# A change to a kernel

A Trainium2 kernel in Tile. Each change is traced through the code before it is run; then its result is given, and at the end why.

## The inputs

From the reference program:

~~~python
D_MODEL = 1024
BATCH = 1
SEQ = 256
DEPTH = 2
CTX_LEN = 256
GRID_W = 64
D_FF = 2816
N_MOD = 9
ROPE_BASE = 10000.0
Q_BLOCK = 128
NEG_INF = -1e30
EPS = 1e-6
SUBLN_EPS = 1e-5
MLA_HEADS = 4
MLA_Q_RANK = 256
MLA_KV_RANK = 128
MLA_NOPE = 64
MLA_ROPE = 32
MLA_V = 64
MLA_SCALE = (MLA_NOPE + MLA_ROPE) ** -0.5
DIFF_HEADS = 4
DIFF_HEAD = 32
DIFF_V = 2 * DIFF_HEAD
DIFF_SCALE = DIFF_HEAD ** -0.5
NA_HEADS = 4
NA_HEAD = 64
NA_ROWS = 8
NA_COLS = 16
NA_SCALE = NA_HEAD ** -0.5
GQA_HEADS = 4
GQA_KV_HEADS = 2
GQA_HEAD = 64
WINDOW = 128
GQA_SCALE = GQA_HEAD ** -0.5
N_BRANCH = 4
BRANCH_W = 256
DIFF_QK_W = DIFF_HEADS * 2 * DIFF_HEAD
DIFF_V_W = DIFF_HEADS * DIFF_V
NA_W = NA_HEADS * NA_HEAD
GQA_Q_W = GQA_HEADS * GQA_HEAD
GQA_KV_W = GQA_KV_HEADS * GQA_HEAD
IN_SIZES = (MLA_Q_RANK, MLA_KV_RANK, MLA_ROPE,
            DIFF_QK_W, DIFF_QK_W, DIFF_V_W,
            NA_W, NA_W, NA_W,
            GQA_Q_W, GQA_KV_W, GQA_KV_W)
IN_COLS = 2464
~~~

The reference program's inputs, by name, type and shape:

~~~text
x: float32 [1, 256, 1024]
c: float32 [1, 1024]
ctx: float32 [1, 256, 1024]
c_ctx: float32 [1024]
w_ada: float32 [2, 1024, 9216]
b_ada: float32 [2, 9216]
norm_ffn1: float32 [2, 1024]
ffn1_w_gu: float32 [2, 1024, 5632]
ffn1_w_down: float32 [2, 2816, 1024]
norm_mix: float32 [2, 1024]
w_in: float32 [2, 1024, 2464]
mla_q_norm: float32 [2, 256]
mla_w_uq: float32 [2, 256, 384]
mla_kv_norm: float32 [2, 128]
mla_w_ukv: float32 [2, 128, 512]
diff_lam: float32 [2, 4, 32]
diff_subln: float32 [2, 64]
na_rpb: float32 [2, 4, 15, 31]
gqa_sink: float32 [2, 4]
w_branch: float32 [2, 4, 256, 1024]
w_gate: float32 [2, 4, 1024, 1024]
b_gate: float32 [2, 4, 1024]
w_out: float32 [2, 1024, 1024]
norm_ffn2: float32 [2, 1024]
ffn2_w_gu: float32 [2, 1024, 5632]
ffn2_w_down: float32 [2, 2816, 1024]
final_norm: float32 [1024]
~~~

## The kernel

This version passes the check below. Parts that the changes do not touch are left out, as marked.

~~~python
import math
from contextlib import ExitStack
import numpy as np
import concourse.bass as bass
import concourse.tile as tile
import concourse.bacc as bacc
from concourse import mybir
from concourse.masks import make_identity
F32 = mybir.dt.float32
F32R = mybir.dt.float32r
I32 = mybir.dt.int32
AF = mybir.ActivationFunctionType
ALU = mybir.AluOpType
AX = mybir.AxisListType
PSUM = bass.MemoryType.PSUM
P = 128
D = 1024
KD = D // P
S = 256
T = 512
FF = 2816
KF = FF // P
DEPTH = 2
NMOD = 9
EPS = 1e-6
SUB_EPS = 1e-5
NEG = -1e30
GRID_W = 64
# ... lines 29 to 40 stand in the diff
def body(nc, tc, es, a):
    pers = es.enter_context(tc.tile_pool(name="pers", bufs=1))
    wp = es.enter_context(tc.tile_pool(name="wp", bufs=5))
    up = es.enter_context(tc.tile_pool(name="up", bufs=8))
    tp = es.enter_context(tc.tile_pool(name="tp", bufs=2))
    psmm = es.enter_context(tc.tile_pool(name="psmm", bufs=4, space=PSUM))
    pss = es.enter_context(tc.tile_pool(name="pss", bufs=2, space=PSUM))
    pst = es.enter_context(tc.tile_pool(name="pst", bufs=1, space=PSUM))
    psa = es.enter_context(tc.tile_pool(name="psa", bufs=1, space=PSUM))
    ident = pers.tile([P, P], F32, name="ident")
    make_identity(nc, ident)
    ones = pers.tile([P, 1], F32, name="ones")
    nc.vector.memset(ones, 1.0)
    blk = pers.tile([P, 2], F32, name="blk")
    nc.vector.memset(blk, 0.0)
    nc.vector.memset(blk[0:64, 0:1], 1.0)
    nc.vector.memset(blk[64:128, 1:2], 1.0)
    par = pers.tile([P, PAR_N], F32, name="par")
    nc.sync.dma_start(par, a["par"])
    def part(name):
        o, shape = PAR[name]
        n = int(np.prod(shape))
        v = par[:, o:o + n]
        if len(shape) == 1:
# ... lines 65 to 83 stand in the diff
    nc.scalar.dma_start(dlam, a["dlam"])
    nlam = pers.tile([P, DEPTH], F32, name="nlam")
    for l in range(DEPTH):
        lam_init = 0.8 - 0.6 * math.exp(-0.3 * l)
        pr = tp.tile([P, 2, 32], F32, name="pr", tag="small64")
        d2 = dlam[:, l].rearrange("p (a b) d -> p a b d", b=2)
        nc.vector.tensor_mul(pr, d2[:, :, 0, :], d2[:, :, 1, :])
        sm = tp.tile([P, 2], F32, name="sm", tag="sm2")
        nc.vector.tensor_reduce(sm, pr, axis=AX.X, op=ALU.add)
# ... lines 93 to 96 left out
        nc.vector.tensor_scalar(nlam[:, l:l + 1], dd, -lam_init, None, op0=ALU.add)
    subl = pers.tile([P, DEPTH], F32, name="subl")
    for l in range(DEPTH):
        nc.vector.tensor_scalar(subl[:, l:l + 1], subg[:, l:l + 1], 1.0 - (0.8 - 0.6 * math.exp(-0.3 * l)), None, op0=ALU.mult)
    def weights(src, shape):
        n = shape[1] * shape[2]
        raw = wp.tile([P, 1024], F32, name="wraw", tag="wraw", bufs=3)
        rv = raw[:, :n].rearrange("p (k c) -> p k c", k=shape[1])
        nc.sync.dma_start(rv, src)
        hi = wp.tile([P, 1024], F32R, name="whi", tag="whi")
        lo = wp.tile([P, 1024], F32R, name="wlo", tag="wlo")
        nc.scalar.copy(hi[:, :n], raw[:, :n])
        nc.vector.tensor_sub(lo[:, :n], raw[:, :n], hi[:, :n])
        return (hi[:, :n].rearrange("p (k c) -> p k c", k=shape[1]),
                lo[:, :n].rearrange("p (k c) -> p k c", k=shape[1]))
    def mm3(ps, lw, rw, start, stop):
        (lh, ll), (rh, rl) = lw, rw
        nc.tensor.matmul(ps, lh, rh, start=start, stop=False)
        nc.tensor.matmul(ps, lh, rl, start=False, stop=False)
        nc.tensor.matmul(ps, ll, rh, start=False, stop=stop)
    def rsqrt_cols(ps, n, inv, eps):
        v = tp.tile([P, 8], F32, name="rv", tag="rv")
        nc.vector.tensor_scalar(v[:, :n], ps, inv, eps, op0=ALU.mult, op1=ALU.add)
        y = tp.tile([P, 8], F32, name="ry", tag="ry")
        q = tp.tile([P, 8], F32, name="rq", tag="rq")
        nc.vector.tensor_scalar(y[:, :n].bitcast(I32), v[:, :n].bitcast(I32), -0.5, 1597463007.0, op0=ALU.mult, op1=ALU.add)
        for _ in range(3):
            nc.vector.tensor_mul(q[:, :n], y[:, :n], y[:, :n])
# ... lines 125 to 143 stand in the diff
            self.n = {hv: 0 for hv in halves}
        def add(self, k, hv):
            if hv not in self.acc:
                return
            acc = self.acc[hv]
            src = h[k][:, hv[0]:hv[1]]
            if self.n[hv] == 0:
                nc.scalar.activation(acc, src, AF.Square)
            else:
                sq = tp.tile([P, S], F32, name="sq", tag="nt", bufs=3)
                nc.scalar.activation(sq, src, AF.Square)
                nc.vector.tensor_add(acc, acc, sq)
            self.n[hv] += 1
    def new_u():
# ... lines 158 to 206 stand in the diff
        m = mods[(l, i)]
        w = pool.tile([P, D], F32, name="wa", tag="wa", bufs=2)
        nc.sync.dma_start(w, a["wada"][(l * NMOD + i - 2) * KD + t])
        for v in range(2):
            junk = pool.tile([P, D], F32, name="junk", tag="junk", bufs=1)
            nc.vector.scalar_tensor_tensor(junk, w, 1.0, sbc[:, v], op0=ALU.mult, op1=ALU.mult, accum_out=m[:, t, v:v + 1])
    def ada_end(l, i):
        m = mods[(l, i)]
        nc.vector.tensor_add(m, m, bada[:, l, i].unsqueeze(2).to_broadcast([P, KD, 2]))
        if i in (1, 4, 7):
            g = gains[:, {1: 0, 4: 2, 7: 4}[i] + l].unsqueeze(2).to_broadcast([P, KD, 2])
            nc.vector.scalar_tensor_tensor(m, m, 1.0, g, op0=ALU.add, op1=ALU.mult)
        if i in (2, 8):
            nc.vector.tensor_scalar(m, m, 0.5, None, op0=ALU.mult)
    def ada_jobs(l, ids):
        return [(l, i, t) for i in ids for t in range(KD)]
# ... lines 223 to 233 stand in the diff
                    ada_end(l, i)
    def residual(k, ps, hv, off, gate):
        v = 0 if hv == LAT else 1
# ... lines 237 to 243 stand in the diff
            nc.scalar.activation(sg[:, :ntok], pg[:, :ntok], AF.Silu)
            af = fp.tile([P, T], F32, name="af", tag="af", bufs=3)
            nc.vector.tensor_mul(af[:, :ntok], sg[:, :ntok], pu[:, :ntok])
            ah = fp.tile([P, T], F32R, name="ah", tag="ah", bufs=10)
            al = fp.tile([P, T], F32R, name="al", tag="al", bufs=10)
            nc.scalar.copy(ah[:, :ntok], af[:, :ntok])
            nc.vector.tensor_sub(al[:, :ntok], af[:, :ntok], ah[:, :ntok])
# ... lines 251 to 256 stand in the diff
            j = j0
# ... lines 258 to 264 stand in the diff
                    act.append(activate(group[2 * e][1], group[2 * e + 1][1]))
                    jobs.run(2)
                j = 2
            for j in range(j, j1):
                g = pair(j)
                for w_, p_ in g:
                    for k in range(KD):
                        mm3(p_[:, :ntok], wk(w_, k), uk(u, k, 0, ntok), k == 0, k == KD - 1)
                act.append(activate(g[0][1], g[1][1]))
                jobs.run(2)
            nk = j1 - j0
            last = c == len(FF_CHUNKS) - 1
            skew = SKEW if last and len(halves) > 1 else 0
            def down(m, w_, lo, hi):
                ps = psmm.tile([P, 512], F32, name="pd", tag="mm")
                for k in range(nk):
                    mm3(ps[:, :hi - lo], wk(w_, k), (act[k][0][:, lo:hi], act[k][1][:, lo:hi]), k == 0, k == nk - 1)
                return ps
            for m in range(KD - skew):
                ps = down(m, weights(a[wd][l, m, :, j0:j1, :], [P, nk, P]), 0, ntok)
                for hv in halves:
                    residual(m, ps, hv, hv[0], gate)
                    if last:
                        nstats.add(m, hv)
                jobs.run(1)
            if last:
                tail = []
                for m in range(KD - skew, KD):
                    def f(hv, m=m, w_=weights(a[wd][l, m, :, j0:j1, :], [P, nk, P])):
                        residual(m, down(m, w_, *hv), hv, 0, gate)
                        nstats.add(m, hv)
                    tail.append(f)
                finish_phase(tail, nstats, halves, nxt)
# ... lines 298 to 304 stand in the diff
        def tile_(name, tag, bufs, dt=F32):
            return mp.tile([P, T], dt, name=name, tag=tag, bufs=bufs)
        def xt(name="x"):
            return tile_(name, "x", NX)
        def qk(name, dt=F32R):
            return tile_(name, "qk", NQK, dt)
        def mm_psum(name):
            return psmm.tile([P, 512], F32, name=name, tag="mm")
        def proj(tile_id, ntok):
            w_ = weights(a["win"][l, tile_id], [P, KD, P])
            ps = mm_psum("pj")
            for k in range(KD):
                mm3(ps[:, :ntok], wk(w_, k), uk(u, k, 0, ntok), k == 0, k == KD - 1)
            return ps
        def rotate(dst, src, which, rows=(0, P)):
            r0, r1 = rows
            tab = 0 if which == 32 else 2
            sh = tp.tile([P, S], F32, name="sh", tag="nt", bufs=3)
            nc.vector.stream_shuffle(sh[r0:r1], src[r0:r1, :S], SH32 if which == 32 else SH64)
            nc.vector.tensor_mul(sh[r0:r1], sh[r0:r1], rope[r0:r1, tab + 1])
            nc.vector.tensor_mul(dst[r0:r1, :S], src[r0:r1, :S], rope[r0:r1, tab])
            nc.vector.tensor_add(dst[r0:r1, :S], dst[r0:r1, :S], sh[r0:r1])
        def evac(ps, ntok, scale=None, which=0):
# ... lines 328 to 335 left out
        def vtok(src_list, width):
            pv = [mm_psum("pv") for _ in range(4)]
            k0 = 0
            for src, nk in src_list:
                w_ = weights(src, [P, nk, width])
                for kk in range(nk):
                    k = k0 + kk
                    for t in range(4):
                        mm3(pv[t][:, :width], uk(u, k, t * P, (t + 1) * P), wk(w_, kk), k == 0, k == KD - 1)
                k0 += nk
            return pv
# ... lines 347 to 350 left out
        def gate_part(i, part):
            sg = mp.tile([P, 2, T], F32, name="sig", tag="sig", bufs=2)
            for e in range(2):
                m = part * 2 + e
                w_ = weights(a["wgate"][l, i, m], [P, KD, P])
                ps = mm_psum("pgt")
                for k in range(KD):
                    mm3(ps[:, :nq], wk(w_, k), uk(u, k, 0, nq), k == 0, k == KD - 1)
                nc.vector.tensor_scalar(sg[:, e, :nq], ps[:, :nq], bgate[:, l, i, m:m + 1], None, op0=ALU.add)
            nc.scalar.activation(sg[:, :, :nq], sg[:, :, :nq], AF.Sigmoid)
            sigs[(i, part)] = sg
        def merge_part(i, part):
            y, sg = ys[i], sigs.pop((i, part))
            if part % 2 == 0:
                wbs[i] = weights(a["wbr"][l, i, part // 2], [P, 2, 512])
            wb = wbs[i]
            for e in range(2):
                m = part * 2 + e
                ps = mm_psum("pbr")
                c0 = (m % 4) * P
                for k in range(2):
                    mm3(ps[:, :nq], (wb[0][:, k, c0:c0 + P], wb[1][:, k, c0:c0 + P]), (y[k][0][:, :nq], y[k][1][:, :nq]), k == 0, k == 1)
                if i == 0:
                    nc.vector.tensor_mul(merged[:, m, :nq], ps[:, :nq], sg[:, e, :nq])
                else:
                    nc.vector.tensor_mul(sg[:, e, :nq], ps[:, :nq], sg[:, e, :nq])
# ... lines 377 to 404 stand in the diff
            wq = weights(a["wuq"][l], [P, 2, 384])
            for hd in range(4):
                if hd % 2 == 0:
                    pk = mm_psum("pk")
                    mm3(pk, (wkv[0][:, 0, hd * 64:hd * 64 + P], wkv[1][:, 0, hd * 64:hd * 64 + P]), ckn, True, True)
                kt_ = qk("mk", F32)
                r0 = (hd % 2) * 64
                nc.vector.tensor_copy(kt_[0:64], pk[r0:r0 + 64])
                nc.scalar.copy(kt_[64:96], kr[64:96])
                pq = mm_psum("pq")
                for k in range(2):
                    mm3(pq[:96, :nq], (wq[0][:, k, hd * 96:(hd + 1) * 96], wq[1][:, k, hd * 96:(hd + 1) * 96]), (cqn[k][0][:, :nq], cqn[k][1][:, :nq]), k == 0, k == 1)
                qt_ = qk("mq", F32)
                nc.scalar.activation(qt_[:96, :nq], pq[:96, :nq], AF.Copy, scale=MLA_SCALE)
                rotate(qt_, qt_, 32, (64, 96))
                Q["A", hd], K["A", hd] = [qt_[:96]], [kt_[:96]]
# ... lines 421 to 427 left out
        def diff_proj(p, is_q):
            ntok = nq if is_q else T
            x = evac(proj((DQ if is_q else DK) + p, ntok), ntok, DIFF_SCALE if is_q else None, 32)
            xh, xl = tile_("xh", "xs", 4, F32R), tile_("xl", "xs", 4, F32R)
            nc.scalar.copy(xh[:, :ntok], x[:, :ntok])
            nc.vector.tensor_sub(xl[:, :ntok], x[:, :ntok], xh[:, :ntok])
            DX[p, is_q] = (xh, xl)
        def diff_stack(hd):
            for n in range(2):
                r = (hd % 2) * 64 + n * 32
                for is_q, which in ((False, (0, 1, 0)), (True, (0, 0, 1))):
                    ntok = nq if is_q else T
                    t_ = qk("ds")
                    for b, w_ in enumerate(which):
                        nc.gpsimd.dma_start(t_[b * 32:(b + 1) * 32, :ntok], DX[hd // 2, is_q][w_][r:r + 32, :ntok])
# ... lines 443 to 451 stand in the diff
            if scale is not None:
                nc.scalar.activation(t_[r0:r0 + 64, :nq], src[r0:r0 + 64, :nq], AF.Copy, scale=scale)
                nc.vector.scalar_tensor_tensor(t_[r1:r1 + 64, :nq], src[r0:r0 + 64, :nq], scale, t_[r0:r0 + 64, :nq], op0=ALU.mult, op1=ALU.subtract)
            else:
                nc.scalar.copy(t_[r0:r0 + 64, :nq], src[r0:r0 + 64, :nq])
                nc.vector.tensor_sub(t_[r1:r1 + 64, :nq], src[r0:r0 + 64, :nq], t_[r0:r0 + 64, :nq])
            return [t_, t_]
        def stack_k(src, r0):
            kh, kl = qk("kh"), qk("kl")
            r1 = 64 - r0
            nc.scalar.copy(kh[r0:r0 + 64], src[r0:r0 + 64])
            nc.vector.tensor_sub(kl[r0:r0 + 64], src[r0:r0 + 64], kh[r0:r0 + 64])
            for t_ in (kh, kl):
                nc.gpsimd.dma_start(t_[r1:r1 + 64], t_[r0:r0 + 64])
# ... lines 466 to 490 left out
        bias = {}
        def na_bias(hd):
            b_ = mp.tile([P, 2, S], F32, name="nab", tag="nab", bufs=1)
# ... lines 494 to 502 left out
        class Unit:
            def __init__(self, br, hd, hv, qt):
                self.br, self.hd, self.hv, self.qt = br, hd, hv, qt
                self.k0 = 0 if hv == LAT else S
                self.nkey = T - self.k0
            def score(self):
# ... lines 509 to 511 left out
                for n in range(2 if br == "B" else 1):
# ... lines 513 to 515 left out
                    qs, ks = Q[key], K[key]
# ... lines 517 to 550 left out
            def turn(self):
                kt = self.nkey // P
                tps = pst.tile([P, 4, P], F32, name="tps", tag="t")
# ... lines 554 to 558 left out
        def values(units):
# ... lines 560 to 563 left out
            for b in range(kt):
                for un in units:
                    nc.tensor.matmul(av[un.qt * 64:(un.qt + 1) * 64], V[br](u0.k0 // P + b, hd), un.pT[:, b], start=b == 0, stop=b == kt - 1)
            if hd % 2 == 0 and hv == LAT:
                yf[br] = xt("yf")
            r0 = (hd % 2) * 64
            for un in units:
                nc.vector.tensor_copy(yf[br][r0:r0 + 64, hv[0] + un.qt * P:hv[0] + (un.qt + 1) * P], av[un.qt * 64:(un.qt + 1) * 64])
        def finish_pair(br, p):
            y = yf.pop(br)
# ... lines 574 to 595 stand in the diff
        def M(i, p):
# ... lines 597 to 605 stand in the diff
            "B3": [lambda: na_proj(0), G(1, 0)],
            "C0": [M(1, 0), lambda: na_proj(1), lambda: na_bias(1)],
            "C1": [G(1, 1), M(1, 1), lambda: na_bias(2)],
            "C2": [G(1, 2), M(1, 2), lambda: na_bias(3)],
            "C3": [G(1, 3), M(1, 3), g_k, lambda: g_q(0)],
            "D0": [G(2, 0), M(2, 0), lambda: g_q(1)],
            "D1": [G(2, 1), M(2, 1)],
            "D2": [G(2, 2), M(2, 2)],
            "D3": [G(2, 3), M(2, 3), G(3, 0)],
        }
        units = [Unit(br, hd, hv, qt) for br in "ABCD" for hd in range(4) for hv in qh for qt in range(2)]
        per = 2 * len(qh)
        units[0].score()
        for n, un in enumerate(units):
# ... lines 620 to 664 left out
        tail = []
        for m in range(KD - skew, KD):
            def f(hv, m=m, w_=weights(a["wout"][l, m], [P, KD, P])):
                residual(m, out_mm(w_, *hv), hv, 0, gate)
                nstats.add(m, hv)
            tail.append(f)
        finish_phase(tail, nstats, qh, nxt)
        return nstats
    both = (LAT, CTX)
    stats = Stats(both)
    for k in range(KD):
        for hv in both:
            stats.add(k, hv)
    def first_opening(stats, nrm, pair, fp):
        st = fp.tile([P, KD, 32], F32, name="st", tag="st", bufs=1)
        nc.vector.memset(st, 0.0)
        nc.scalar.activation(st[:, :, 0:2], cpart, AF.Silu)
        A, B = nrm.A, nrm.B
        group = []
# ... lines 684 to 690 stand in the diff
                nc.sync.dma_start(w, a["wada0"][f, :, 2 * n:2 * n + 2])
                for z in range(2):
# ... lines 693 to 701 stand in the diff
            for i in range(2):
                nc.tensor.matmul(pb[:, 2 * i:2 * i + 2], ev[:, i * P:(i + 1) * P], sel, start=True, stop=True)
# ... lines 704 to 718 stand in the diff
    nrm = norm(0, 1)
# ... lines 720 to 726 stand in the diff
                    return [(weights(a["wgu1"][0, j, e], [P, KD, P]), psmm.tile([P, 512], F32, name="pgu", tag="mm")) for e in range(2)]
                def opening(stats=stats, nrm=nrm, fp=fp):
# ... lines 729 to 761 stand in the diff
    f = {k: np.asarray(v) for k, v in i.items()}
    o = {}
    z = np.zeros
    def kmaj(w, ncol):
        *lead, K, C = w.shape
        n = len(lead)
        w = w.reshape(*lead, K // P, P, C // ncol, ncol)
        return w.transpose(*range(n), n + 2, n + 1, n, n + 3)
    o["hT"] = np.concatenate([f["x"][0], f["ctx"][0]], 0).T.reshape(KD, P, T)
    o["cc"] = np.broadcast_to(np.stack([f["c"][0], f["c_ctx"]])[None], (P, 2, D))
    o["wada"] = f["w_ada"].transpose(0, 2, 1).reshape(DEPTH * NMOD * KD, P, D)[2 * KD:]
    o["wada0"] = f["w_ada"][0, :, :2 * D].reshape(KD, P, 2, KD, P).transpose(3, 1, 0, 2, 4).reshape(KD, P, KD, 2 * P)
    o["bada"] = f["b_ada"].reshape(DEPTH, NMOD, KD, P).transpose(3, 0, 1, 2)
    o["gains"] = np.concatenate([f["norm_ffn1"], f["norm_mix"], f["norm_ffn2"]], 0).reshape(6, KD, P).transpose(2, 0, 1)
    o["gfin"] = f["final_norm"].reshape(KD, P).T
    for n in "12":
        w = f[f"ffn{n}_w_gu"].reshape(DEPTH, D, 2, FF).transpose(0, 2, 1, 3)
        o["wgu" + n] = kmaj(w, P).transpose(0, 2, 1, 3, 4, 5)
# ... lines 780 to 786 stand in the diff
    o["wukv"] = kv.transpose(0, 1, 3, 2, 4).reshape(DEPTH, P, 1, 512)
    o["qng"] = f["mla_q_norm"].reshape(DEPTH, 2, P).transpose(2, 0, 1)
    o["kvg"] = f["mla_kv_norm"].reshape(DEPTH, 1, P).transpose(2, 0, 1)
    o["subg"] = np.concatenate([f["diff_subln"]] * 2, 1).T
    o["dlam"] = np.broadcast_to(f["diff_lam"][None], (P, DEPTH, 4, 32))
    o["sink"] = np.broadcast_to(f["gqa_sink"][None], (P, DEPTH, 4))
    o["rpb"] = np.pad(f["na_rpb"], ((0, 0), (0, 0), (0, 0), (48, 48)))
    wb = f["w_branch"].reshape(DEPTH, 4, 4, 64, D)
    wb = np.concatenate([wb[:, :3], wb[:, 3:][:, :, [0, 2, 1, 3]]], 1).reshape(DEPTH, 4, 256, D)
    o["wbr"] = kmaj(wb, 512)
    o["wgate"] = kmaj(f["w_gate"], P)
    o["bgate"] = f["b_gate"].reshape(DEPTH, 4, KD, P).transpose(3, 0, 1, 2)
    o["wout"] = kmaj(f["w_out"], P)
    t = np.arange(S)
    pos = np.stack([t // GRID_W, t % GRID_W]).astype(np.float32)
    def tables(dim):
        half = dim // 2
        fr = np.power(np.float32(10000.0), -np.arange(0, half, 2, dtype=np.float32) / np.float32(half)).astype(np.float32)
        c, s = z((P, S), np.float32), z((P, S), np.float32)
        for p in range(P):
            r = p % dim
            ax, w = r // half, r % half
            ang = pos[ax] * fr[w % (half // 2)]
            c[p] = np.cos(ang)
            s[p] = np.sin(ang) if w >= half // 2 else -np.sin(ang)
        return c, s
    o["rope"] = np.stack([*tables(32), *tables(64)], 1)
    q, k = np.arange(P)[:, None], np.arange(P)[None, :]
    o["gmask"] = np.stack([np.where(k <= q, 0.0, NEG), np.where(k >= q, 0.0, NEG)], 1).astype(np.float32)
    qc, kc = (np.arange(P) % GRID_W)[:, None], (np.arange(S) % GRID_W)[None, :]
    cs = np.clip(qc - 8, 0, GRID_W - 16)
# ... lines 818 to 826 stand in the diff
    aps = {}
    for n, v in arrays.items():
        aps[n] = nc.dram_tensor(n, v.shape, mybir.dt.from_np(v.dtype), kind="ExternalInput").ap()
    aps["out_0_dram"] = nc.dram_tensor("out_0_dram", (KD, P, S), F32, kind="ExternalOutput").ap()
    with tile.TileContext(nc) as tc, ExitStack() as es:
        body(nc, tc, es, aps)
    return nc
def kernel(**inputs):
# ... lines 835 to 838 left out
    o = np.asarray(r.results[0]["out_0_dram"])
    return np.ascontiguousarray(o.reshape(D, S).T).reshape(1, S, D)
~~~

## The check

Each version is built for the chip and then run in the instruction-level simulator with its race detector on. The run must end, and the outputs must be finite and agree with the reference within bounds. A version can fail by a data race, a semaphore race, a deadlock, NaN or inf, wrong values, a read of memory that it has not written, or a refusal by the build. The simulator fills memory that was never written with NaN and refuses most reads of bytes that still belong to an earlier tile. Tile gives a tile its slot at its first write; tiles of one tag take their slots in the order in which the code first writes them, while other ready work may be reordered; a deadlock over slots is found when the kernel is built.

## Change 1, to the kernel above

~~~diff
--- before.py
+++ after.py
@@ -29,12 +29,12 @@
 MLA_SCALE = (64 + 32) ** -0.5
 DIFF_SCALE = 32 ** -0.5
 Q8 = 64 ** -0.5
-WIN_TILES = [list(range(0, 128)), list(range(128, 256)), list(range(256, 384)), list(range(384, 416)) * 4,
+WIN_TILES = [list(range(0, 128)), list(range(128, 256)), list(range(256, 384)),
              list(range(416, 544)), list(range(544, 672)), list(range(672, 800)), list(range(800, 928)),
              list(range(1184, 1312)), list(range(1312, 1440)), list(range(1440, 1568)), list(range(1568, 1696)),
              list(range(1952, 2016)) + list(range(2080, 2144)), list(range(2016, 2080)) + list(range(2144, 2208)),
              list(range(2208, 2336))]
-CQ, CKV, KR, DQ, DK, NQ, NK, GQ, GK = 0, 2, 3, 4, 6, 8, 10, 12, 14
+CQ, CKV, DQ, DK, NQ, NK, GQ, GK = 0, 2, 3, 5, 7, 9, 11, 13
 FF_CHUNKS = [(0, 8), (8, 16), (16, 22)]
 LAT = (0, S)
 CTX = (S, T)
@@ -65,19 +65,17 @@
             return v
         names = "abcd"[:len(shape)]
         return v.rearrange(f"p ({' '.join(names)}) -> p {' '.join(names)}", **{c: d for c, d in zip(names, shape)})
-    cpart, gains, gfin, bada, bgate, qng, kvg, subg, sink = [part(n) for n in PAR]
+    cpart, gains, gfin, bada, bgate, qng, kvg, subg, sink, sel = [part(n) for n in PAR]
     h = []
     for k in range(KD):
         t = pers.tile([P, T], F32, name=f"h{k}")
         nc.scalar.dma_start(t, a["hT"][k])
         h.append(t)
     con = pers.tile([P, CON_N], F32, name="con")
-    nc.scalar.dma_start(con, a["con"])
     rope = con[:, 0:4 * S].rearrange("p (a b) -> p a b", a=4)
     gmask = con[:, 4 * S:5 * S].rearrange("p (a b) -> p a b", a=2)
     nmask = con[:, 5 * S:6 * S]
     rev = con[:, 6 * S:6 * S + P]
-    sel = con[:, 6 * S + P:6 * S + P + 2]
     nsink = pers.tile([P, DEPTH, 4], F32, name="nsink")
     nc.vector.tensor_scalar(nsink, sink, -1.0, None, op0=ALU.mult)
     dlam = tp.tile([P, DEPTH, 4, 32], F32, name="dlam", tag="nt", bufs=3)
@@ -125,19 +123,20 @@
             nc.vector.scalar_tensor_tensor(q[:, :n], q[:, :n], -0.5, v[:, :n], op0=ALU.mult, op1=ALU.mult)
             nc.vector.scalar_tensor_tensor(y[:, :n], q[:, :n], 1.5, y[:, :n], op0=ALU.add, op1=ALU.mult)
         return y
-    def rms(acc, ntok, dim, eps, heads=1):
-        nt = ntok // P
-        ps1 = pss.tile([P, 512], F32, name="ps1", tag="s")
-        for t in range(nt):
-            nc.tensor.matmul(ps1[:, t * heads:(t + 1) * heads], acc[:, t * P:(t + 1) * P], ones if heads == 1 else blk, start=True, stop=True)
-        y = rsqrt_cols(ps1[:, :nt * heads], nt * heads, 1.0 / dim, eps)
-        ps2 = pss.tile([P, 512], F32, name="ps2", tag="s")
-        for t in range(nt):
-            w = P // heads
+    def rms_cols(acc, ntok, dim, eps, heads=1):
+        n = ntok // P * heads
+        ps = pss.tile([P, 512], F32, name="ps1", tag="s")
+        for t in range(ntok // P):
+            nc.tensor.matmul(ps[:, t * heads:(t + 1) * heads], acc[:, t * P:(t + 1) * P], ones if heads == 1 else blk, start=True, stop=True)
+        return rsqrt_cols(ps[:, :n], n, 1.0 / dim, eps)
+    def rms_rows(y, ntok, heads=1):
+        ps = pss.tile([P, 512], F32, name="ps2", tag="s")
+        w = P // heads
+        for t in range(ntok // P):
             for e in range(heads):
                 c = t * heads + e
-                nc.tensor.matmul(ps2[e * w:(e + 1) * w, t * P:(t + 1) * P], y[:, c:c + 1].to_broadcast([P, w]), ident, start=True, stop=True)
-        return ps2
+                nc.tensor.matmul(ps[e * w:(e + 1) * w, t * P:(t + 1) * P], y[:, c:c + 1].to_broadcast([P, w]), ident, start=True, stop=True)
+        return ps
     class Stats:
         def __init__(self, halves):
             self.acc = {hv: tp.tile([P, S], F32, name="acc", tag=f"acc{hv[0]}", bufs=1) for hv in halves}
@@ -158,49 +157,70 @@
         return [(up.tile([P, T], F32R, name="uh", tag="uh"), up.tile([P, T], F32R, name="ul", tag="ul")) for _ in range(KD)]
     class Norm:
         def __init__(self, A, B):
-            self.A, self.B, self.u, self.ps, self.next = A, B, None, {}, {LAT: 0, CTX: 0}
-        def begin(self, stats, hv):
+            self.A, self.B, self.u, self.y, self.ps, self.next = A, B, None, {}, {}, {LAT: 0, CTX: 0}
+        def cols(self, stats, hv):
             if self.u is None:
                 self.u = new_u()
-            self.ps[hv] = rms(stats.acc[hv], S, D, EPS)
+            self.y[hv] = rms_cols(stats.acc[hv], S, D, EPS)
+        def rows(self, hv):
+            self.ps[hv] = rms_rows(self.y[hv], S)
         def step(self, hv, n=1):
             v = 0 if hv == LAT else 1
             for k in range(self.next[hv], min(KD, self.next[hv] + n)):
                 t = tp.tile([P, S], F32, name="nt", tag="nt", bufs=3)
                 nc.vector.tensor_mul(t, h[k][:, hv[0]:hv[1]], self.ps[hv][:, :S])
-                nc.vector.tensor_scalar(t, t, self.A[:, k, v:v + 1], self.B[:, k, v:v + 1], op0=ALU.mult, op1=ALU.add)
+                sc, sh = self.A[:, k, v:v + 1], self.B[:, k, v:v + 1]
+                if k % 2:
+                    nc.scalar.activation(t, t, AF.Identity, bias=sh, scale=sc)
+                else:
+                    nc.vector.tensor_scalar(t, t, sc, sh, op0=ALU.mult, op1=ALU.add)
                 uh, ul = self.u[k]
                 nc.scalar.copy(uh[:, hv[0]:hv[1]], t)
                 nc.vector.tensor_sub(ul[:, hv[0]:hv[1]], t, uh[:, hv[0]:hv[1]])
             self.next[hv] += n
+        def rest(self, stats, hv, between):
+            between[0]()
+            self.cols(stats, hv)
+            between[1]()
+            self.rows(hv)
+            self.step(hv, 2)
+            between[2]()
+            self.step(hv, 3)
+            between[3]()
+            self.step(hv, 3)
     def finish_phase(tail, stats, halves, nxt):
-        for z, hv in enumerate(halves):
-            for n, f in enumerate(tail):
-                f(hv)
-                if z and nxt is not None:
-                    nxt.step(halves[0], 2)
-            if nxt is not None:
-                nxt.begin(stats, hv)
-                if hv == halves[-1]:
-                    for x in halves:
-                        nxt.step(x, KD)
+        for f in tail:
+            f(halves[0])
+        if nxt is None:
+            return
+        if len(halves) == 1:
+            nxt.rest(stats, halves[0], [lambda: None] * 4)
+        else:
+            nxt.rest(stats, halves[0], [lambda f=f: f(halves[1]) for f in tail])
     def uk(u, k, lo, hi):
         return (u[k][0][:, lo:hi], u[k][1][:, lo:hi])
     def wk(w, k):
         return (w[0][:, k], w[1][:, k])
-    def first_products(u, halves, group):
-        for hv in halves:
-            for k in range(KD):
+    def first_products(nrm, stats, halves, group, between=None):
+        def part(hv, ks):
+            for k in ks:
                 for w_, p_, hs in group:
                     if hv in hs:
-                        mm3(p_[:, hv[0]:hv[1]], wk(w_, k), uk(u, k, *hv), k == 0, k == KD - 1)
+                        mm3(p_[:, hv[0]:hv[1]], wk(w_, k), uk(nrm.u, k, *hv), k == 0, k == KD - 1)
+        if len(halves) == 1:
+            part(halves[0], range(KD))
+            return
+        nrm.rest(stats, halves[1], [lambda ks=ks: part(halves[0], ks) for ks in (range(0, 3), range(3, 6), range(6, 7), range(7, 8))])
+        if between is not None:
+            between()
+        part(halves[1], range(KD))
     mods = {}
     for l in range(DEPTH):
         for i in range(NMOD):
             mods[(l, i)] = pers.tile([P, KD, 2], F32, name=f"mod{l}_{i}")
     def ada_prepare(pool):
         sbc = pool.tile([P, 2, D], F32, name="sbc", bufs=1)
-        nc.scalar.dma_start(sbc, a["cc"])
+        nc.sync.dma_start(sbc, a["cc"])
         nc.scalar.activation(sbc, sbc, AF.Silu)
         return sbc
     def ada_tile(l, i, t, pool, sbc):
@@ -223,11 +243,13 @@
     class Jobs:
         def __init__(self, todo, pool):
             self.todo, self.rate, self.due, self.pool = todo, len(todo) / 60, 0.0, pool
-            self.sbc = ada_prepare(pool) if todo else None
+            self.sbc = None
         def run(self, slots):
             self.due += slots * self.rate
             while self.todo and self.due >= 1:
                 self.due -= 1
+                if self.sbc is None:
+                    self.sbc = ada_prepare(self.pool)
                 l, i, t = self.todo.pop(0)
                 ada_tile(l, i, t, self.pool, self.sbc)
                 if t == KD - 1:
@@ -237,7 +259,7 @@
         nc.vector.scalar_tensor_tensor(h[k][:, hv[0]:hv[1]], ps[:, off:off + S], gate[:, k, v:v + 1], h[k][:, hv[0]:hv[1]],
                                        op0=ALU.mult, op1=ALU.add)
     SKEW = 4
-    def ffn(l, u, gate, wgu, wd, halves, nxt, jobs, fp, opening=None):
+    def ffn(l, nrm, stats, gate, wgu, wd, halves, nxt, jobs, fp, opening=None):
         ntok = S * len(halves)
         def activate(pg, pu):
             sg = fp.tile([P, T], F32, name="sg", tag="sg", bufs=2)
@@ -251,6 +273,7 @@
             return ah, al
         def pair(j):
             return [(weights(a[wgu][l, j, e], [P, KD, P]), psmm.tile([P, 512], F32, name="pgu", tag="mm")) for e in range(2)]
+        u = nrm.u
         nstats = Stats(halves)
         for c, (j0, j1) in enumerate(FF_CHUNKS):
             act = []
@@ -258,7 +281,7 @@
             if c == 0:
                 if opening is None:
                     group = pair(0) + pair(1)
-                    first_products(u, halves, [(w_, p_, halves) for w_, p_ in group])
+                    first_products(nrm, stats, halves, [(w_, p_, halves) for w_, p_ in group])
                 else:
                     group = opening()
                 for e in range(2):
@@ -298,7 +321,8 @@
         return nstats
     SH32 = list(range(8, 16)) + list(range(0, 8)) + list(range(24, 32)) + list(range(16, 24))
     SH64 = list(range(16, 32)) + list(range(0, 16))
-    def mix(l, u, gate, qh, nxt, mp):
+    def mix(l, nrm, stats, gate, qh, nxt, mp):
+        u = nrm.u
         nq = S * len(qh)
         lam_init = 0.8 - 0.6 * math.exp(-0.3 * l)
         both = (LAT, CTX)
@@ -377,28 +401,33 @@
                     nc.gpsimd.tensor_add(merged[:, m, :nq], merged[:, m, :nq], sg[:, e, :nq])
         Q, K, V = {}, {}, {}
         ML = {}
-        def latent_norm(pss_, ntok, g, dim):
-            cfs = []
-            acc = xt("cacc")
-            for n, ps in enumerate(pss_):
-                cf = xt("cf")
-                nc.scalar.copy(cf[:, :ntok], ps[:, :ntok])
-                if n == 0:
-                    nc.vector.tensor_mul(acc[:, :ntok], cf[:, :ntok], cf[:, :ntok])
-                else:
-                    sq = xt("csq")
-                    nc.vector.tensor_mul(sq[:, :ntok], cf[:, :ntok], cf[:, :ntok])
-                    nc.vector.tensor_add(acc[:, :ntok], acc[:, :ntok], sq[:, :ntok])
-                cfs.append(cf)
-            ps2 = rms(acc, ntok, dim, EPS)
-            out = []
-            for n, cf in enumerate(cfs):
-                nc.vector.scalar_tensor_tensor(cf[:, :ntok], ps2[:, :ntok], g[:, l, n:n + 1], cf[:, :ntok], op0=ALU.mult, op1=ALU.mult)
-                ch, cl = tile_("ch", "yh", NY, F32R), tile_("cl", "yl", NY, F32R)
-                nc.scalar.copy(ch[:, :ntok], cf[:, :ntok])
-                nc.vector.tensor_sub(cl[:, :ntok], cf[:, :ntok], ch[:, :ntok])
-                out.append((ch, cl))
-            return out
+        class LatentNorm:
+            def __init__(self, pss_, ntok, g, dim):
+                self.ntok, self.g = ntok, g
+                self.cfs = []
+                acc = xt("cacc")
+                for n, ps in enumerate(pss_):
+                    cf = qk("cf", F32)
+                    nc.scalar.copy(cf[:, :ntok], ps[:, :ntok])
+                    if n == 0:
+                        nc.scalar.activation(acc[:, :ntok], ps[:, :ntok], AF.Square)
+                    else:
+                        sq = xt("csq")
+                        nc.scalar.activation(sq[:, :ntok], ps[:, :ntok], AF.Square)
+                        nc.vector.tensor_add(acc[:, :ntok], acc[:, :ntok], sq[:, :ntok])
+                    self.cfs.append(cf)
+                self.y = rms_cols(acc, ntok, dim, EPS)
+            def out(self):
+                ntok = self.ntok
+                ps2 = rms_rows(self.y, ntok)
+                out = []
+                for n, cf in enumerate(self.cfs):
+                    nc.vector.scalar_tensor_tensor(cf[:, :ntok], ps2[:, :ntok], self.g[:, l, n:n + 1], cf[:, :ntok], op0=ALU.mult, op1=ALU.mult)
+                    ch, cl = tile_("ch", "yh", NY, F32R), tile_("cl", "yl", NY, F32R)
+                    nc.scalar.copy(ch[:, :ntok], cf[:, :ntok])
+                    nc.vector.tensor_sub(cl[:, :ntok], cf[:, :ntok], ch[:, :ntok])
+                    out.append((ch, cl))
+                return out
         def mla_up():
             ckn, cqn, kr = ML["ckn"], ML["cqn"], ML["kr"]
             wkv = weights(a["wukv"][l], [P, 1, 512])
@@ -443,9 +472,20 @@
                     (Q if is_q else K)["B", hd, n] = [t_[:96]]
         def diff_v():
             dv = mp.tile([P, 4, 256], F32, name="vt", tag="vt", bufs=2)
-            for t, ps in enumerate(vtok([(a["wdv"][l, b], 4) for b in range(2)], 256)):
+            krt = mp.tile([P, 4, 32], F32, name="krt", tag="nab", bufs=1)
+            for t, ps in enumerate(vtok([(a["wdv"][l, :, k0:k1], k1 - k0) for k0, k1 in ((0, 3), (3, 6), (6, 8))], 288)):
                 nc.scalar.copy(dv[:, t], ps[:, :256])
+                nc.scalar.copy(krt[:, t], ps[:, 256:288])
             V["B"] = lambda t, hd: dv[:, t, hd * 64:(hd + 1) * 64]
+            ML["krt"] = krt
+        def rotary_key():
+            tps = pst.tile([P, 4, P], F32, name="tps", tag="t")
+            for t in range(4):
+                nc.tensor.transpose(tps[0:32, t], ML["krt"][:, t], ident)
+            kr = xt("kr")
+            nc.vector.tensor_copy(kr[64:96], tps[0:32].rearrange("p a b -> p (a b)"))
+            rotate(kr, kr, 32, (64, 96))
+            ML["kr"] = kr
         def stack_q(src, r0, scale):
             t_ = qk("sq")
             r1 = 64 - r0
@@ -574,22 +614,27 @@
             if br == "B":
                 sq = xt("ysq")
                 nc.vector.tensor_mul(sq[:, :nq], y[:, :nq], y[:, :nq])
-                ps2 = rms(sq, nq, 64, SUB_EPS, heads=2)
+                ps2 = rms_rows(rms_cols(sq, nq, 64, SUB_EPS, heads=2), nq, heads=2)
                 nc.vector.scalar_tensor_tensor(y[:, :nq], ps2[:, :nq], subl[:, l:l + 1], y[:, :nq], op0=ALU.mult, op1=ALU.mult)
             yh, yl = tile_("yh", "yh", NY, F32R), tile_("yl", "yl", NY, F32R)
             nc.scalar.copy(yh[:, :nq], y[:, :nq])
             nc.vector.tensor_sub(yl[:, :nq], y[:, :nq], yh[:, :nq])
             ys.setdefault("ABCD".index(br), []).append((yh, yl))
-        opens = [(t_, weights(a["win"][l, t_], [P, KD, P]), mm_psum("pj")) for t_ in (CKV, CQ, CQ + 1, KR)]
-        first_products(u, both, [(w_, p_, qh if t_ in (CQ, CQ + 1) else both) for t_, w_, p_ in opens])
-        pckv, pcq0, pcq1, pkr = [o[2] for o in opens]
-        ML["ckn"] = latent_norm([pckv], T, kvg, 128)[0]
-        ML["cqn"] = latent_norm([pcq0, pcq1], nq, qng, 256)
-        kr = xt("kr")
-        nc.scalar.copy(kr[64:96], pkr[64:96])
-        rotate(kr, kr, 32, (64, 96))
-        ML["kr"] = kr
-        gate_part(0, 0)
+        opens = [(t_, weights(a["win"][l, t_], [P, KD, P]), mm_psum("pj")) for t_ in (CKV, CQ, CQ + 1)]
+        first_products(nrm, stats, both, [(w_, p_, qh if t_ != CKV else both) for t_, w_, p_ in opens],
+                       None if len(qh) > 1 else lambda: gate_part(0, 0))
+        pckv, pcq0, pcq1 = [o[2] for o in opens]
+        if len(qh) > 1:
+            n_kv, n_q = LatentNorm([pckv], T, kvg, 128), LatentNorm([pcq0, pcq1], nq, qng, 256)
+        else:
+            n_q, n_kv = LatentNorm([pcq0, pcq1], nq, qng, 256), LatentNorm([pckv], T, kvg, 128)
+        diff_v()
+        ML["ckn"] = n_kv.out()[0]
+        ML["cqn"] = n_q.out()
+        if len(qh) > 1:
+            gate_part(0, 0)
+        rotary_key()
+        gate_part(0, 1)
         mla_up()
         def G(i, p):
             return lambda: gate_part(i, p)
@@ -597,9 +642,9 @@
             return lambda: merge_part(i, p)
         fills = {
             "A0": [lambda: diff_proj(0, False), lambda: diff_proj(0, True)],
-            "A1": [diff_v, lambda: diff_stack(0)],
-            "A2": [lambda: diff_proj(1, False)],
-            "A3": [lambda: diff_proj(1, True), lambda: diff_stack(1), G(0, 1)],
+            "A1": [lambda: diff_proj(1, False), lambda: diff_stack(0)],
+            "A2": [lambda: diff_proj(1, True)],
+            "A3": [lambda: diff_stack(1), ],
             "B0": [M(0, 0), G(0, 2), M(0, 1), lambda: diff_stack(2)],
             "B1": [M(0, 2), G(0, 3), M(0, 3), lambda: diff_stack(3)],
             "B2": [ng_v, lambda: na_bias(0)],
@@ -684,7 +729,7 @@
         def products(f):
             for w_, p_ in group:
                 mm3(p_, wk(w_, f), uk(nrm.u, f, 0, T), f == 0, f == KD - 1)
-        for f in range(KD):
+        def ada(f):
             pa = pst.tile([P, 2 * P], F32, name="pa", tag="t")
             for n in range(4):
                 w = fp.tile([P, 2, 2 * P], F32, name="w0", tag="ah" if n % 2 else "al", bufs=10)
@@ -693,9 +738,6 @@
                     kk = 2 * n + z
                     g = kk % 4
                     nc.tensor.matmul(pa[g * 32:(g + 1) * 32], st[:, kk], w[:, z], start=kk < 4, stop=kk >= 4)
-            if f == 0:
-                for hv in both:
-                    nrm.begin(stats, hv)
             ev = fp.tile([P, 2 * P], F32, name="ev", tag="sg", bufs=2)
             nc.vector.tensor_copy(ev, pa)
             pb = psa.tile([P, 4], F32, name="pb", tag="av")
@@ -704,15 +746,23 @@
             nc.vector.tensor_scalar(B[:, f], pb[:, 0:2], bada[:, 0, 0, f:f + 1], None, op0=ALU.add)
             nc.vector.tensor_scalar(A[:, f], pb[:, 2:4], bada[:, 0, 1, f:f + 1], 1.0, op0=ALU.add, op1=ALU.add)
             nc.vector.tensor_scalar(A[:, f], A[:, f], gains[:, 0, f:f + 1], None, op0=ALU.mult)
+        for f in range(2):
+            ada(f)
+        for hv in both:
+            nrm.cols(stats, hv)
+        ada(2)
+        group += pair(0)
+        ada(3)
+        group += pair(1)
+        for hv in both:
+            nrm.rows(hv)
+        for f in range(KD):
             for hv in both:
                 nrm.step(hv)
-            if f in (1, 3):
-                group += pair(f // 2)
-            if f == 3:
-                for z in range(4):
-                    products(z)
-            elif f > 3:
-                products(f)
+            if f + 4 < KD:
+                ada(f + 4)
+            products(f)
+        nc.sync.dma_start(con, a["con"])
         return group
     def norm(l, i):
         return Norm(mods[(l, i)], mods[(l, i - 1)])
@@ -720,7 +770,7 @@
     for l in range(DEPTH):
         last = l == DEPTH - 1
         hs = (LAT,) if last else both
-        with tc.tile_pool(name=f"f1_{l}", bufs=1) as fp:
+        with tc.tile_pool(name=f"f1_{l}", bufs=1, reuse_waits="tile") as fp:
             jobs, opening = Jobs(ada_jobs(0, range(2, NMOD)) if l == 0 else [], fp), None
             if l == 0:
                 def pair0(j):
@@ -729,33 +779,33 @@
                     return first_opening(stats, nrm, pair0, fp)
                 nrm.u = new_u()
             nxt = norm(l, 4)
-            stats = ffn(l, nrm.u, mods[(l, 2)], "wgu1", "wd1", both, nxt, jobs, fp, opening)
+            stats = ffn(l, nrm, stats, mods[(l, 2)], "wgu1", "wd1", both, nxt, jobs, fp, opening)
             assert not jobs.todo
         nrm = nxt
-        with tc.tile_pool(name=f"mx_{l}", bufs=1) as mp:
+        with tc.tile_pool(name=f"mx_{l}", bufs=1, reuse_waits="tile") as mp:
             nxt = norm(l, 7)
-            stats = mix(l, nrm.u, mods[(l, 5)], hs, nxt, mp)
+            stats = mix(l, nrm, stats, mods[(l, 5)], hs, nxt, mp)
         nrm = nxt
-        with tc.tile_pool(name=f"f2_{l}", bufs=1) as fp:
+        with tc.tile_pool(name=f"f2_{l}", bufs=1, reuse_waits="tile") as fp:
             jobs, nxt = Jobs([] if last else ada_jobs(l + 1, range(NMOD)), fp), None
             if not last:
                 nxt = norm(l + 1, 1)
-            stats = ffn(l, nrm.u, mods[(l, 8)], "wgu2", "wd2", hs, nxt, jobs, fp)
+            stats = ffn(l, nrm, stats, mods[(l, 8)], "wgu2", "wd2", hs, nxt, jobs, fp)
             assert not jobs.todo
         nrm = nxt
     op = es.enter_context(tc.tile_pool(name="op", bufs=3))
-    ps = rms(stats.acc[LAT], S, D, EPS)
+    ps = rms_rows(rms_cols(stats.acc[LAT], S, D, EPS), S)
     for k in range(KD):
         t = op.tile([P, S], F32, name="ot", tag="ot")
         nc.vector.scalar_tensor_tensor(t, h[k][:, :S], gfin[:, k:k + 1], ps[:, :S], op0=ALU.mult, op1=ALU.mult)
         nc.sync.dma_start(a["out_0_dram"][k], t)
 PAR_SHAPES = [("cpart", (KD, 2)), ("gains", (6, KD)), ("gfin", (KD,)), ("bada", (DEPTH, NMOD, KD)), ("bgate", (DEPTH, 4, KD)), ("qng", (DEPTH, 2)),
-              ("kvg", (DEPTH, 1)), ("subg", (DEPTH,)), ("sink", (DEPTH, 4))]
+              ("kvg", (DEPTH, 1)), ("subg", (DEPTH,)), ("sink", (DEPTH, 4)), ("sel", (2,))]
 PAR, PAR_N = {}, 0
 for _n, _s in PAR_SHAPES:
     PAR[_n] = (PAR_N, _s)
     PAR_N += int(np.prod(_s))
-CON_N = 6 * S + P + 2
+CON_N = 6 * S + P
 NX, NQK, NY, NP, NPT = 4, 9, 3, 2, 3
 NBW = 127
 def layout(i):
@@ -780,7 +830,7 @@
         o["wd" + n] = kmaj(f[f"ffn{n}_w_down"], P)
     win = f["w_in"]
     o["win"] = np.stack([kmaj(win[:, :, c], P)[:, 0] for c in WIN_TILES], 1)
-    o["wdv"] = win[:, :, 928:1184].reshape(DEPTH, 2, 4, P, 256).transpose(0, 1, 3, 2, 4)
+    o["wdv"] = np.concatenate([win[:, :, 928:1184], win[:, :, 384:416]], 2).reshape(DEPTH, KD, P, 288).transpose(0, 2, 1, 3)
     o["wngv"] = np.concatenate([win[:, :, 1696:1952], win[:, :, 2336:2464]], 2).reshape(DEPTH, 4, 2, P, 384).transpose(0, 1, 3, 2, 4)
     o["wuq"] = f["mla_w_uq"].reshape(DEPTH, 2, P, 384).transpose(0, 2, 1, 3)
     kv = f["mla_w_ukv"].reshape(DEPTH, P, 4, 2, 64)
@@ -818,9 +868,9 @@
     o["nmask"] = np.where((kc >= cs) & (kc < cs + 16), 0.0, NEG).astype(np.float32)[(P - 1 - np.arange(P)) ^ 64]
     o["rev"] = np.eye(P, dtype=np.float32)[(P - 1 - np.arange(P)) ^ 64]
     o["cpart"] = np.stack([f["c"][0], f["c_ctx"]]).reshape(2, KD, P).transpose(2, 1, 0)
+    o["sel"] = (np.arange(P)[:, None] % 32 == np.arange(2)[None]).astype(np.float32)
     o["par"] = np.concatenate([o.pop(n).reshape(P, -1) for n in PAR], 1)
-    sel = (np.arange(P)[:, None] % 32 == np.arange(2)[None]).astype(np.float32)
-    o["con"] = np.concatenate([o.pop(n).reshape(P, -1) for n in ("rope", "gmask", "nmask", "rev")] + [sel], 1)
+    o["con"] = np.concatenate([o.pop(n).reshape(P, -1) for n in ("rope", "gmask", "nmask", "rev")], 1)
     return {k_: np.ascontiguousarray(v) for k_, v in o.items()}
 def build(arrays):
     nc = bacc.Bacc("TRN2", target_bir_lowering=False, num_devices=1)
~~~

### Trace

1. Hunks in diff order.
 - `WIN_TILES` loses the rotary-key tile; tile indices renumber.
 - `sel` moves from `con` to `par`; the `con` load moves to the end of `first_opening`.
 - `rms` splits into `rms_cols` and `rms_rows` (pss tag "s", tp tags rv/ry/rq).
 - `Norm` gains `cols`, `rows`, `rest`; odd k go through a ScalarE Identity.
 - `finish_phase` and `first_products` interleave a half's norm with products of the other half.
 - `sbc` is loaded lazily, on sync.
 - `ffn` and `mix` take `nrm, stats`.
 - `LatentNorm` puts `cf` in tag "qk".
 - `diff_v` yields 288 columns and `krt` (tag "nab"); `rotary_key` transposes it through pst.
 - The opening of `mix` and fills A1 to A3 are reordered.
 - `first_opening` runs `ada` ahead.
 - Pools get `reuse_waits="tile"`.
 - `layout` packs `wdv`, `par` and `con` anew.

2. Indices. The list now holds 0:128, 128:256 (CQ 0, 1), 256:384 (CKV 2), 416 and 544 (DQ 3, 4), 672 and 800 (DK 5, 6), 1184 and 1312 (NQ 7, 8), 1440 and 1568 (NK 9, 10), two GQ tiles (11, 12), and 2208 (GK 13). `CQ, CKV, DQ, DK, NQ, NK, GQ, GK = 0, 2, 3, 5, 7, 9, 11, 13` agrees. No printed line still uses `KR`.

3. Constants. `PAR_SHAPES` ends with ("sel", (2,)), and `o["sel"]`, shape (128, 2), is set before `o["par"]` pops it. `part` returns `par[:, o:o+2]`. `con` is 4S + S + S + P = `CON_N`, and `rev` ends exactly there. Does anything read `con` before its new DMA? `first_opening` now reads `sel` from `par`; the readers of `rope`, masks and `rev` stand in `mix`, which is traced after layer 0's `ffn` has called `opening()`. The write therefore precedes every printed read.

4. Opening, by hand. `nrm.u = new_u()` is done by the caller, so `cols` leaves u alone. `ada(0)`, `ada(1)`, both `cols`, `ada(2)`, `pair(0)`, `ada(3)`, `pair(1)`, both `rows`. At f=0 `step` reads A[:, 0] and B[:, 0], written by `ada(0)`; then `ada(4)`, then `products(0)`. At f=4 the step needs `ada(4)`, issued at f=0. At f=7 it needs `ada(7)`, issued at f=3, and no more follow. `group` has four entries by the first product, filling psmm's four banks. Two `ps1` and then two `ps2` pass through pss's two slots; the ps1 tiles are released by `rsqrt_cols`. Both `y` tiles live at once, and "ry" inherits two buffers from tp.

5. `rest` in `finish_phase`. With both halves, the tail has SKEW=4 entries in `ffn`, and `between` is indexed 0 to 3. Steps 2+3+3 make eight. The closure `lambda f=f: f(halves[1])` binds f. For one half, `ffn` gives an empty tail and four no-ops are supplied. `mix` takes its `skew` from unprinted lines, so its tail length cannot be confirmed there. Is the acc for LAT complete when `cols` reads it? Every `f(halves[0])` runs first. New u tiles are written while CTX products run, but those read `act`, or `out_mm`'s operand, whose body is left out.

6. The CTX half is finished in the next phase: `nrm.rest(stats, halves[1], ...)`. `nstats = Stats(halves)` is created before that on tag acc256 with one buffer. Does the new acc displace the old? Its first write is in `add`, long after `cols` read the old one, and a slot is taken at first write. Layer 1's `mix` receives stats from `ffn` with `both`, so `acc[CTX]` exists. Its second ffn has only LAT, where `first_products` runs `part` alone and u was completed in `finish_phase`.

7. PSUM bits in `first_products`. LAT writes columns 0:256 and CTX 256:512 of one bank. The PSUM page of the Trainium skill says a start clears the bits of the whole bank over the quadrants, so CTX's k==0 must follow LAT's k==7. LAT's products are traced in ranges 0–3, 3–6, 6, 7, all before `part(halves[1], ...)`, and LAT's u is ready before any CTX u. They write the same bank of the same tile, and Tile keeps such matmuls in traced order on the TensorE queue, and matmuls complete in program order.

8. `between` in layer 1: `gate_part(0, 0)` runs with three opens holding three psmm banks and at most three weight slots. It needs one bank and one weight at a time out of 4 and 5. It reads columns 0:nq=256, all LAT, already written.

9. Identity on ScalarE: `bias=sh, scale=sc` are [P, 1] pointers, which the ScalarE page allows as per-partition operands. In place on `t`, elementwise; the result differs only in rounding.

10. `LatentNorm`. Three `cf` tiles in "qk" (9 slots), then eight for the heads in `mla_up`. Would 11 block? The `cf` tiles end in `out()`, called before `mla_up`. Tag "x" holds two cacc and one csq, then kr: at most 4. Both `y` tiles live in two "ry" slots, and `diff_v` allocates none. ScalarE reads the same bank twice in turn. `scalar_tensor_tensor` has one PSUM input.

11. `diff_v`. Host: (DEPTH, KD, P, 288) transposed to (DEPTH, P, KD, 288); slices 0:3, 3:6, 6:8 give 864, 864 and 576 columns in a 1024-wide tile. k runs 0 to 7, start and stop correct. 288 fp32 fit a bank. All four psmm banks are needed, and the opens' banks are released by the ScalarE reads in the constructors. `krt` takes the 128 partitions × 4 × 32, every element written.

12. `rotary_key`: transpose of [128, 32] gives [32, 128] in `tps[0:32, t]`; four cover 512 tokens in one bank, and a start by a later transpose clears bits, not data. The copy reads partitions 0:32 and writes 64:96, one input only. `rotate` and `mla_up` read rows 64:96 only. The old tile held the same 32 dims at rows 64:96 by repetition. "nab" is reused by `na_bias` in B2, after the transposes.

13. Fills. "xs" has 4 slots, filled by `diff_proj(0, ...)`. `diff_proj(1, False)` in A1 must wait for `diff_stack(1)` in A3, the last reader of DX[0]. Is that a cycle? `diff_stack(1)` needs "qk" slots: 8+4+4=16 against 9, so it needs seven head tiles back, through A3's scores. Those need pT and probably `yf`. Tag "x" meanwhile holds x for 1F, x for 1T, and yf of pair 0 then pair 1: four at most. psmm banks are freed by `evac`, which needs no xs slot. The scheduler may run the DMAs of `diff_stack(1)` first, being of another tag. No closed loop appears, though `evac` and the score loop are left out.

14. Sigs: (0,0) and (0,1) fill "sig"'s two slots; M(0,0) in B0 frees one before G(0,2). "vt": dv comes first; B's units need no psmm bank in the printed lines, so a waiting `ng_v` would not stall them.

15. Lazy `sbc`: `run` tests None before the first `ada_tile`; counts of 44+20=64 slots still exceed 60. `reuse_waits` is a builder option whose effect no printed line shows.

16. Weighing: no fault was found. The riskiest access is the waiting xs write of `diff_proj(1, ...)` over DX[0], closed by the x-slot count of step 13; next the rotary key, closed by `nc.vector.tensor_copy(kr[64:96], ...)` before `rotate`. The forecast is a pass, with a slot deadlock as the remaining doubt.

Verdict before the run: it passes the check (chance of passing: 79 in 100).

### Result

The version passed the check.

## Why change 1 passed

A near version deadlocked:

~~~text
DeadlockException: Deadlock detected!
Tile csq_3633 (needed by I-3634, InstActivation from kernel.py::417) is waiting for a slot of tag 'x' of pool 'mx_0' (bufs=4); all of that tag's slots are held by cacc_3627, cf_3605, cf_3628, cf_3631.
Tile nab_5875 (needed by I-5876, InstDMACopy from kernel.py::539) is waiting for a slot of tag 'nab' (without tag= or offset=, a tile's tag is its name) of pool 'mx_0' (bufs=1); all of that tag's slots are held by nab_5359.
[cut]
~~~

From that version to this one:

~~~diff
--- before.py
+++ after.py
@@ -66,5 +66,5 @@
         names = "abcd"[:len(shape)]
         return v.rearrange(f"p ({' '.join(names)}) -> p {' '.join(names)}", **{c: d for c, d in zip(names, shape)})
-    cpart, gains, gfin, bada, bgate, qng, kvg, subg, sink = [part(n) for n in PAR]
+    cpart, gains, gfin, bada, bgate, qng, kvg, subg, sink, sel = [part(n) for n in PAR]
     h = []
     for k in range(KD):
@@ -77,5 +77,4 @@
     nmask = con[:, 5 * S:6 * S]
     rev = con[:, 6 * S:6 * S + P]
-    sel = con[:, 6 * S + P:6 * S + P + 2]
     nsink = pers.tile([P, DEPTH, 4], F32, name="nsink")
     nc.vector.tensor_scalar(nsink, sink, -1.0, None, op0=ALU.mult)
@@ -409,5 +408,5 @@
                 acc = xt("cacc")
                 for n, ps in enumerate(pss_):
-                    cf = xt("cf")
+                    cf = qk("cf", F32)
                     nc.scalar.copy(cf[:, :ntok], ps[:, :ntok])
                     if n == 0:
@@ -802,10 +801,10 @@
         nc.sync.dma_start(a["out_0_dram"][k], t)
 PAR_SHAPES = [("cpart", (KD, 2)), ("gains", (6, KD)), ("gfin", (KD,)), ("bada", (DEPTH, NMOD, KD)), ("bgate", (DEPTH, 4, KD)), ("qng", (DEPTH, 2)),
-              ("kvg", (DEPTH, 1)), ("subg", (DEPTH,)), ("sink", (DEPTH, 4))]
+              ("kvg", (DEPTH, 1)), ("subg", (DEPTH,)), ("sink", (DEPTH, 4)), ("sel", (2,))]
 PAR, PAR_N = {}, 0
 for _n, _s in PAR_SHAPES:
     PAR[_n] = (PAR_N, _s)
     PAR_N += int(np.prod(_s))
-CON_N = 6 * S + P + 2
+CON_N = 6 * S + P
 NX, NQK, NY, NP, NPT = 4, 9, 3, 2, 3
 NBW = 127
@@ -870,7 +869,7 @@
     o["rev"] = np.eye(P, dtype=np.float32)[(P - 1 - np.arange(P)) ^ 64]
     o["cpart"] = np.stack([f["c"][0], f["c_ctx"]]).reshape(2, KD, P).transpose(2, 1, 0)
+    o["sel"] = (np.arange(P)[:, None] % 32 == np.arange(2)[None]).astype(np.float32)
     o["par"] = np.concatenate([o.pop(n).reshape(P, -1) for n in PAR], 1)
-    sel = (np.arange(P)[:, None] % 32 == np.arange(2)[None]).astype(np.float32)
-    o["con"] = np.concatenate([o.pop(n).reshape(P, -1) for n in ("rope", "gmask", "nmask", "rev")] + [sel], 1)
+    o["con"] = np.concatenate([o.pop(n).reshape(P, -1) for n in ("rope", "gmask", "nmask", "rev")], 1)
     return {k_: np.ascontiguousarray(v) for k_, v in o.items()}
 def build(arrays):
~~~

The riskiest place is the pair of `LatentNorm` constructors. Both now run before either `out()`, so in `mx_0` the second norm's `cacc` and `csq` and all three `cf` are wanted together, where the old `latent_norm` finished one norm before the next began.

The line that keeps this right is `cf = qk("cf", F32)`. The three `cf` tiles take three of tag "qk"'s nine slots, and tag "x" holds only two `cacc` and one `csq`, within NX = 4.

The near version wrote `cf = xt("cf")`. Its first message line names the pair: `csq_3633` waits for tag 'x', whose four slots are held by `cacc_3627, cf_3605, cf_3628, cf_3631`. The three `cf` are read last in `out()`, traced after both constructors and `diff_v()`. The first norm's `out()` needs a `ps2` of tag "s", which is first written after the second norm's `ps1` of that tag, and that `ps1` waits for `csq`. `cacc_3627` is read by `rms_cols`, which needs the sum that includes `csq`. So no holder can be released before the waiter.

The message shows that a tile waits while all slots of its tag are held; that a hold lasts until the tile's last reader fits it but is not stated there. The 'nab' line is likely a consequence: `na_bias` comes later. The `sel` hunks also differ, but the tag 'x' line does not involve them.

The trace in hindsight. Step 10 decided it: it names `cf` in "qk" and counts "two cacc and one csq, then kr: at most 4", which is right.

Step 8's "It needs one bank and one weight at a time out of 4 and 5" omits that `wraw` has three buffers; the 4 and 5 themselves are right.

Step 15's "44+20=64 slots still exceed 60" agrees with the code: 22 pairs at 2, and 8+8+4 down products at 1.

Step 5's "four no-ops are supplied" is not reached from `ffn`: its only one-half call has `nxt` None, so `finish_phase` returns first; the no-ops serve `mix` in layer 1.

Steps 5, 13 and 14 rest partly on left-out lines (`skew` in `mix`, `evac`, the score loop, `ng_v`). The pass settles their doubt about slots in this build, and step 15's about `reuse_waits` being accepted. A chip run: not run.

To carry over. When a change splits a helper so that two instances are open before either is finished, recount the live tiles of each tag at the widest point against its `bufs`, including temporaries needed to finish an instance.
